# A change to a kernel

A Trainium2 kernel in raw Bass. Each change is traced through the code before it is run; then its result is given, and at the end why.

## The inputs

From the reference program:

~~~python
D_MODEL = 1024
BATCH = 1
SEQ = 512
DEPTH = 1
DEC_BATCH = 8
DEC_SEQ = 1
PAST_LEN = 4096
PAGE_SIZE = 128
D_A = D_MODEL
D_B = D_MODEL
D_C = D_MODEL
K_A = 3
K_B = 31
CHUNK = 128
C_GROUPS = 8
C_HEAD = D_C // C_GROUPS
N_BRANCH = 3
SPLIT_WIDTHS = (D_A, D_A, D_A, D_B, D_B, D_C, D_C, N_BRANCH * D_MODEL)
D_IN_TOTAL = 3 * D_A + 2 * D_B + 2 * D_C + N_BRANCH * D_MODEL
N_EXPERTS = 16
N_EXPERT_GROUPS = 4
EXPERTS_PER_GROUP = N_EXPERTS // N_EXPERT_GROUPS
TOP_K = 2
D_EXPERT = D_MODEL // 2
ALPHA = (2 * DEPTH) ** 0.25
BETA = (8 * DEPTH) ** -0.25
LN_EPS = 1e-5
kernel_name = 'parallel_conv_chunkmlp_moe_decode_step'
_drawn_inputs = setup_inputs
def setup_inputs(seed: int = 0) -> dict:
    key = jax.random.key(seed)
    ks = iter(jax.random.split(key, 40))
    f32 = jnp.float32
    def nrm(shape, scale):
        return jax.random.normal(next(ks), shape, f32) * scale
    return {
        'x_prompt': nrm((BATCH, SEQ, D_MODEL), 1.0),
        'x_sample': nrm((DEC_BATCH, DEC_SEQ, D_MODEL), 1.0),
        'state_conv_a': nrm((DEPTH, DEC_BATCH, K_A - 1, D_A), 1.0),
        'state_conv_b': nrm((DEPTH, DEC_BATCH, K_B - 1, D_B), 1.0),
        'w_in': nrm((DEPTH, D_MODEL, D_IN_TOTAL), D_MODEL ** -0.5),
        'conv_a_w': nrm((DEPTH, K_A, D_A), K_A ** -0.5),
        'w_a_out': nrm((DEPTH, D_A, D_MODEL), BETA * D_A ** -0.5),
        'conv_b_w': nrm((DEPTH, K_B, D_B), K_B ** -0.5),
        'conv_b_bias': nrm((DEPTH, D_B), 0.02),
        'norm_b_g': 1.0 + nrm((DEPTH, D_B), 0.1),
        'norm_b_b': nrm((DEPTH, D_B), 0.02),
        'w_b_out': nrm((DEPTH, D_B, D_MODEL), BETA * D_B ** -0.5),
        'v_norm_g': 1.0 + nrm((DEPTH, D_C), 0.1),
        'v_norm_b': nrm((DEPTH, D_C), 0.02),
        'w_spatial': nrm((DEPTH, C_GROUPS, CHUNK, CHUNK), CHUNK ** -0.5),
        'b_spatial': 1.0 + nrm((DEPTH, C_GROUPS, CHUNK), 0.1),
        'w_c_out': nrm((DEPTH, D_C, D_MODEL), BETA * D_C ** -0.5),
        'w_o': nrm((DEPTH, D_MODEL, D_MODEL), BETA * D_MODEL ** -0.5),
        'ln1_g': 1.0 + nrm((DEPTH, D_MODEL), 0.1),
        'ln1_b': nrm((DEPTH, D_MODEL), 0.02),
        'router_w': nrm((D_MODEL, N_EXPERTS), D_MODEL ** -0.5),
        'router_b': nrm((N_EXPERTS,), 0.01),
        'expert_w_gate': nrm((DEPTH, N_EXPERTS, D_MODEL, D_EXPERT), D_MODEL ** -0.5),
        'expert_w_up': nrm((DEPTH, N_EXPERTS, D_MODEL, D_EXPERT), D_MODEL ** -0.5),
        'expert_w_down': nrm((DEPTH, N_EXPERTS, D_EXPERT, D_MODEL), BETA * D_EXPERT ** -0.5),
        'ln2_g': 1.0 + nrm((DEPTH, D_MODEL), 0.1),
        'ln2_b': nrm((DEPTH, D_MODEL), 0.02),
    }
def setup_inputs(seed=0):
    import zlib
    import numpy as np
    out = dict(_drawn_inputs(seed))
    spreads = {}
    factors = {'norm_b_b': 8.0, 'v_norm_b': 2.778, 'ln2_b': 2.816, 'conv_b_bias': 3.829}
    for name, (base, spread) in spreads.items():
        noise = np.random.default_rng([zlib.crc32(name.encode()), seed]).standard_normal(out[name].shape)
        drawn = base * np.exp(spread * noise) if base else spread * noise
        out[name] = __import__('jax').numpy.asarray(drawn.astype(out[name].dtype))
    for name, factor in factors.items():
        out[name] = (out[name] * factor).astype(out[name].dtype)
    return out
~~~

## The kernel

This version passes the check below. Parts that the changes do not touch are left out, as marked.

~~~python
from contextlib import ExitStack
import concourse.bass as bass
from concourse import mybir
F32 = mybir.dt.float32
F32R = mybir.dt.float32r
BF16 = mybir.dt.bfloat16
I32 = mybir.dt.int32
ALU = mybir.AluOpType
ACT = mybir.ActivationFunctionType
AX = mybir.AxisListType
P = 128
D = 1024
KB = D // P
TP, TS = 512, 8
T = TP + TS
HALF = T // 2
NTB = 5
KA, KC = 3, 31
# ... lines 19 to 25 stand in the diff
R_CONVB, R_CONVA, R_BIAS, R_NBG, R_NBB, R_VG, R_VB, R_L1G, R_L1B, R_STA = 0, 31, 34, 35, 36, 37, 38, 39, 40, 41
NROWS = R_STA + 2 * TS
N_S1 = 0
N_GA = N_S1 + 6 * KB
# ... lines 30 to 33 left out
N_END = N_WO + KB
ROUNDS = [("rows", 1), ("xs", 0), ("sb0", 1), ("sb1", 0), ("ws0", 1), ("ws1", 0),
# ... lines 36 to 43 stand in the diff
class Tally:
    def __init__(self, eng, sem, start=0):
        self.eng, self.sem, self.base, self.n, self.var = eng, sem, start, 0, None
# ... lines 47 to 52 left out
    def wait(self, lag=0):
        self.eng.wait_ge(self.sem, self.value(lag))
# ... lines 55 to 59 left out
def rep(ap, axis, n):
    v = ap.unsqueeze(axis)
    shape = list(v.shape)
    shape[axis] = n
    return v.to_broadcast(shape)
def build(nc, x_prompt, x_sample, state_conv_a, state_conv_b, w_in, conv_a_w, w_a_out, conv_b_w, conv_b_bias,
          norm_b_g, norm_b_b, w_b_out, v_norm_g, v_norm_b, w_spatial, b_spatial, w_c_out, w_o, ln1_g, ln1_b,
# ... lines 67 to 73 stand in the diff
    c_out_v = w_c_out[0].rearrange("(k p) n -> p k n", p=P)
    o_v = w_o[0].rearrange("(k p) n -> p k n", p=P)
# ... lines 76 to 78 left out
    with ExitStack() as ctx:
        U = KB * T * 4
        base = (nc.sbuf_base + 31) // 32 * 32
# ... lines 82 to 89 left out
        def place(name, where, shape, dt=F32, plus=0):
            return nc.alloc_sbuf_tensor_at(name, shape, dt, offset=at[where] + plus)
        def sb(name, shape, dt=F32):
            size = 1
            for n in shape[1:]:
                size *= n
            region(name, size * (2 if dt == BF16 else 4))
            return place(name, name, shape, dt)
        def sem(name):
            return ctx.enter_context(nc.semaphore(name))
        p_hi, p_lo = place("p_hi", "P_HI", [P, KB, T], F32R), place("p_lo", "P_LO", [P, KB, T], F32R)
        q_hi, q_lo = place("q_hi", "Q_HI", [P, KB, T], F32R), place("q_lo", "Q_LO", [P, KB, T], F32R)
        x_hi, x_lo = place("x_hi", "X_HI", [P, KB, T], F32R), place("x_lo", "X_LO", [P, KB, T], F32R)
        cb = place("cb", "CB", [P, KB, T])
# ... lines 104 to 107 left out
        sq = place("sq", "Q_LO", [P, KB, T])
        sq_h = place("sq_h", "V", [P, KB, T])
# ... lines 110 to 118 left out
        sb_t = place("sb_t", "Q_LO", [P, KB, TS, KC - 1])
        w_gate = [place("w_gate0", "P_HI", [P, KB, EF]), place("w_gate1", "Q_HI", [P, KB, EF])]
# ... lines 121 to 140 stand in the diff
        w00 = sb("w00", [P, KB])
        ws_t = sb("ws_t", [P, KB, P])
        ident = sb("ident", [P, P])
        mean_w = sb("mean_w", [P, P])
        tail_b = sb("tail_b", [P, KB, 38])
        tail_a = sb("tail_a", [P, KB, 10])
        samp_b = sb("samp_b", [P, KB, TS])
# ... lines 148 to 153 stand in the diff
        tri = sb("tri", [P, P], BF16)
        ones_b = sb("ones_b", [P, P], BF16)
        id_cols = sb("id_cols", [P, NTB, 2], BF16)
        probs, oh1, oh2, t1, t2, posm = (place(f"router{i}", "b_pad", [P, NTB, E], plus=i * NTB * E * 4) for i in range(6))
        e_off, c4 = sb("e_off", [P, NTB, E]), sb("c4", [P, NTB, E])
        mb = sb("mb", [P, NTB, E], BF16)
# ... lines 160 to 168 stand in the diff
        pr = [ctx.enter_context(nc.psum_tensor(f"pr{i}", [P, 2, 512], F32)) for i in range(2)]
        work = [ctx.enter_context(nc.psum_tensor(f"work{i}", [P, 2, 512], F32)) for i in range(2)]
# ... lines 171 to 177 left out
        evacuated = sem("evacuated")
        gated = sem("gated")
# ... lines 180 to 186 stand in the diff
        v_ready = sem("v_ready")
        tails_ready = sem("tails_ready")
# ... lines 189 to 191 left out
        a_split, b_split, c_split, merged_split = sem("a_split"), sem("b_split"), sem("c_split"), sem("merged_split")
        conv_done = sem("conv_done")
        b_normed, b_sig = sem("b_normed"), sem("b_sig")
        spatial_read = sem("spatial_read")
        pos_read = sem("pos_read")
        h_pre = sem("h_pre")
        h_ready = sem("h_ready")
        h_tok_ready = sem("h_tok_ready")
        h_stored = sem("h_stored")
# ... lines 201 to 211 left out
        class Pass:
            def __init__(self, tag):
                self.onehot_ready, self.ids_mm, self.ids_ready = sem(tag + "onehot"), sem(tag + "ids_mm"), sem(tag + "ids_ready")
                self.gathered = [sem(tag + "gathered0"), sem(tag + "gathered1")]
                self.turned, self.hs_t_ready = sem(tag + "turned"), sem(tag + "hs_t")
# ... lines 217 to 220 left out
                self.silu_ready, self.u_ready, self.y_ready = sem(tag + "silu"), sem(tag + "u"), sem(tag + "y_ready")
                self.stored = [sem(tag + "stored0"), sem(tag + "stored1")]
        first, further = Pass("first_"), Pass("more_")
# ... lines 224 to 230 stand in the diff
        READ.update({f"ht{b}": (h_tok_ready, b + 1) for b in range(NTB)})
        def work_wait(eng, name):
            if BEFORE[name]:
                eng.wait_ge(*READ[BEFORE[name]])
# ... lines 235 to 238 left out
        def _(sp):
# ... lines 240 to 248 left out
            def pairs(n0, gate, out_v):
                with sp.Fori(0, KB) as o:
                    load(0, o * 2 + n0, in_v, o * P + gate)
                    load(1, o * 2 + (n0 + 1), out_v, o * P)
# ... lines 253 to 263 left out
            def expert_load(ps, s, e, which):
                dst, src, k, sems = {"gate": (w_gate, gate_v, KB, ps.gate_in), "up": (w_up, up_v, KB, ps.up_in),
                                     "down": (w_down, down_v, FB, ps.down_in)}[which]
                sp.dma_start(dst[s][:], src[:, bass.ds(e * k, k), :]).then_inc(sems[s], 16)
            def expert_pass(ps, row0, n0, ready):
                for s in range(2):
                    if s < len(ready):
                        ready[s]()
                    for which in ("gate", "up", "down"):
                        expert_load(ps, s, s, which)
                if ready:
# ... lines 275 to 281 stand in the diff
                        t = e + n0
                        for which, done in (("gate", ps.gate_done), ("up", ps.up_done), ("down", ps.down_done)):
                            sp.wait_ge(done, t + 1)
                            expert_load(ps, s, e + 2, which)
                        store(s, e, t)
                for s in range(2):
                    store(s, E - 2 + s, n0 + E - 2 + s)
# ... lines 289 to 293 left out
            def h_out():
                for b in range(NTB):
                    n = P if b < 4 else TS
                    sp.wait_ge(h_tok_ready, b + 1)
                    sp.dma_start(h_rows[b * P:b * P + n, :], h_tok[0:n, b, :]).then_inc(h_stored, 16)
            sp.sem_inc(first.stored[0], 16)
            sp.sem_inc(first.stored[1], 16)
            expert_pass(first, 0, 0, [slot0_free, slot1_free, h_out])
# ... lines 302 to 312 stand in the diff
            with sp.Else():
# ... lines 314 to 325 left out
        def _(pool):
# ... lines 327 to 337 left out
            def lower(slot, n):
                pool.wait_ge(w_rounded, n + 1)
                pool.tensor_tensor(w_lo[:, slot], raw[:, slot], w_hi[:, slot].bitcast(F32), ALU.subtract).then_inc(w_split, 1)
# ... lines 341 to 345 left out
            chain.wait()
            pool.affine_select(out=tri[:], in_=tri[:], compare_op=ALU.is_ge, fill=0.0, base=-1,
# ... lines 348 to 361 stand in the diff
                    t = e + n0
# ... lines 363 to 365 left out
                    pool.indirect_dma_start(out=hs[:, e % 2, :], out_offset=None, in_=h_rows,
                                            in_offset=bass.IndirectOffsetOnAxis(ap=ids[:, e:e + 1], axis=0)).then_inc(ps.gathered[e % 2], 16)
            pool.wait_ge(h_stored, 16 * NTB)
            gathers(first, 0)
            def finish(table):
                pool.wait_ge(y_read, 1)
                pool.wait_ge(slots_ready, 2)
                def fetch(b):
                    n = P if b < 4 else TS
                    for dst, slot in ((y_a, slot_a), (y_b, slot_b)):
                        pool.indirect_dma_start(out=dst[0:n, b % 2, :], out_offset=None, in_=table,
                                                in_offset=bass.IndirectOffsetOnAxis(ap=slot[0:n, b:b + 1], axis=0)).then_inc(y_in[b % 2], 16)
                fetch(0)
                fetch(1)
                for b in range(NTB):
                    n = P if b < 4 else TS
                    pool.wait_ge(normed, b + 1)
                    pool.tensor_tensor(fin[0:n, b % 2, :], fin[0:n, b % 2, :], ln2_rows[0:n, 0, :], ALU.mult).then_inc(fin_g, 1)
# ... lines 384 to 396 stand in the diff
            for view, r, k in ((conv_b_w[0], R_CONVB, KC), (conv_a_w[0], R_CONVA, KA), (conv_b_bias, R_BIAS, 1), (norm_b_g, R_NBG, 1),
                               (norm_b_b, R_NBB, 1), (v_norm_g, R_VG, 1), (v_norm_b, R_VB, 1), (ln1_g, R_L1G, 1), (ln1_b, R_L1B, 1),
# ... lines 399 to 436 left out
            def gate_pairs(n0, m0, count, with_b=False):
                with act.Fori(0, count // 2) as i:
                    for b in range(2):
                        mm = i * 2 + (m0 + b)
                        for s in range(2):
                            n = i * 4 + (n0 + 2 * b + s)
                            next_w(s, i * 2 + (n0 // 2 + b), n)
                            if s == 0:
                                act.wait_ge(gated, mm + 26)
                            evacuate(n, pr[s], halves(ev[2 * b + s][:]), ACT.Copy if s else ACT.Sigmoid)
                        if with_b:
                            act.wait_ge(b_normed, i * 2 + (b + 1))
                            act.activation(sig_b[:, bass.ds(i * 2 + b, 1), :], cb[:, bass.ds(i * 2 + b, 1), :], ACT.Sigmoid).then_inc(b_sig, 1)
# ... lines 450 to 463 left out
            def root(name, k):
                act.wait_ge(round_done, DONE[name])
                if k:
# ... lines 467 to 474 stand in the diff
                act.activation(vt[:, c, :].rearrange("p (h t) -> p h t", h=2), work[TILE[f"vt{c}"]][:], ACT.Copy).then_inc(vt_ready, 1)
            for i, (name, k) in enumerate((("tailB", 38), ("tailA", 10), ("tailV", 8))):
                act.wait_ge(round_done, DONE[name])
                act.activation(tails[0:k, i, :].rearrange("p (h t) -> p h t", h=2), work[TILE[name]][0:k], ACT.Copy).then_inc(tails_ready, 1)
# ... lines 479 to 484 left out
            singles(N_U, 8, 8)
# ... lines 486 to 492 stand in the diff
                n = P if b < 4 else TS
                act.wait_ge(round_done, DONE[f"ht{b}"])
                act.activation(h_tok[0:n, b, :].rearrange("p (h t) -> p h t", h=2), work[TILE[f"ht{b}"]][0:n], ACT.Copy).then_inc(h_tok_ready, 1)
            act.wait_ge(proj_done, 2 + N_END)
            act.dma_start(ln2_rows[:, 0, :], ln2_g[0].partition_broadcast(P)).then_inc(late_in, 16)
# ... lines 498 to 512 stand in the diff
                    for s in range(2):
                        expert(ps, s, i * 2 + s + n0, i + i0, True)
                for s in range(2):
                    expert(ps, s, n0 + (E - 2 + s), i0 + (E // 2 - 1), s == 0)
            act.sem_inc(first.hs_t_ready, 1)
            act.sem_inc(first.y_ready, 1)
# ... lines 519 to 525 stand in the diff
                    expert_pass(further, q * E, q * (E // 2))
# ... lines 527 to 540 left out
        def _(pe):
# ... lines 542 to 573 left out
            def project(slot, n, hi, lo):
                pe.wait_ge(w_split, n + 3)
                pe.wait_ge(evacuated, n + 1)
                for k in range(KB):
                    for w, x in ((w_hi, hi), (w_hi, lo), (w_lo, hi)):
                        for h in range(2):
                            mm = pe.matmul(pr[slot][:, h, 0:HALF], w[:, slot, k, :], x[:, k, h * HALF:(h + 1) * HALF],
                                           start=(k == 0 and w is w_hi and x is hi), stop=(k == KB - 1 and w is w_lo))
                mm.then_inc(proj_done, 1)
# ... lines 583 to 591 stand in the diff
                    project(r % 2, j * 6 + r, x_hi, x_lo)
            def pairs(n0, count, hi, lo, ready):
                with pe.Fori(0, count) as o:
                    project(0, o * 2 + n0, x_hi, x_lo)
                    pe.wait_ge(ready, KB)
                    project(1, o * 2 + (n0 + 1), hi, lo)
            def singles(n0, hi, lo):
# ... lines 599 to 615 stand in the diff
                for g in range(KB):
                    mm = pe.transpose(work[TILE[f"vt{c}"]][:, g // 4, g % 4 * P:(g % 4 + 1) * P], v[:, g, c * P:(c + 1) * P], ident[:])
                mm.then_inc(round_done, 1)
            for name, src in (("tailB", tail_b[:]), ("tailA", tail_a[:]), ("tailV", v[:, :, TP:T])):
                work_wait(pe, name)
# ... lines 621 to 625 left out
            for q in range(4):
                work_wait(pe, f"sp{q}")
                for i in range(2):
                    g = 2 * q + i
                    for c in range(4):
                        mm = pe.matmul(work[TILE[f"sp{q}"]][:, i, c * P:(c + 1) * P], vt[:, c, g * P:(g + 1) * P], ws_t[:, g, :],
                                       start=True, stop=True)
                mm.then_inc(round_done, 1)
            singles(N_U, x_hi, x_lo)
            pairs(N_GC, KB, q_hi, q_lo, c_split)
# ... lines 636 to 652 stand in the diff
                n = P if b < 4 else TS
                work_wait(pe, f"ht{b}")
                for k in range(KB):
                    mm = pe.transpose(work[TILE[f"ht{b}"]][0:n, k // 4, k % 4 * P:(k % 4 + 1) * P], m[:, k, b * P:b * P + n], ident[:])
                mm.then_inc(round_done, 1)
            pe.wait_ge(mb_ready, 1)
# ... lines 659 to 669 stand in the diff
                    pe.wait_ge(ps.y_ready, n0 + 1)
                    for s in range(2):
# ... lines 672 to 684 stand in the diff
                for h, (w, landed, done) in enumerate(((w_gate, ps.gate_in, ps.gate_done), (w_up, ps.up_in, ps.up_done))):
# ... lines 686 to 692 stand in the diff
                    turn(ps, 1 - s, t + 1, use + s)
                pe.wait_ge(ps.down_in[s], use * 16 + 16)
                pe.wait_ge(ps.u_ready, t + 1)
# ... lines 696 to 702 stand in the diff
                find_ids(ps, n0)
                turn(ps, 0, n0, i0)
                with pe.Fori(0, E // 2 - 1) as i:
                    for s in range(2):
                        expert(ps, s, i * 2 + s + n0, i + i0, True)
# ... lines 708 to 716 stand in the diff
                    expert_pass(further, q * E, q * (E // 2))
# ... lines 718 to 721 left out
        def _(dve):
            chain = Tally(dve, dve_chain)
            last = [chain]
            def do(ins, tally=chain):
                tally.inc(ins)
                last[0] = tally
            def settle():
                last[0].wait()
# ... lines 730 to 736 stand in the diff
            to_var, to_scale, to_fin = (Tally(dve, s) for s in (var_ready, scale_ready, fin_ready))
            def col(k, r):
                return par[:, bass.ds(k * NROWS + r, 1)]
            def blk(t, k, a=0, b=T):
                return t[:, bass.ds(k, 1), a:b].rearrange("p o t -> p (o t)")
# ... lines 742 to 771 left out
            def branches(j):
# ... lines 773 to 786 left out
                dve.wait_ge(evacuated, j * 6 + (5 + 3))
                settle()
                do(dve.tensor_tensor(acc_a[:], acc_a[:], ev[4][:], ALU.mult), gates)
                settle()
                do(dve.tensor_copy(blk(p_hi, j), acc_a[:]))
# ... lines 792 to 804 stand in the diff
            settle()
            looped = ((chain, 39), (gates, 3), (to(a_split), 1), (to(conv_done), 1))
# ... lines 807 to 812 left out
            def centre(name, z):
                dve.wait_ge(round_done, DONE[name])
                for h in range(2):
                    part = z[:, :, h * HALF:(h + 1) * HALF]
                    do(dve.tensor_tensor(part, part, rep(work[TILE[name]][:, h, 0:HALF], 1, KB), ALU.subtract),
# ... lines 818 to 824 stand in the diff
                do(dve.reciprocal(std[:], std[:]))
                settle()
                do(dve.tensor_tensor(z[:], z[:], rep(std[:], 1, KB), ALU.mult), to(std_used))
                settle()
            def affine(z, k, g, b, tally):
                do(dve.tensor_scalar(z[:, k, :], z[:, k, :], col(k, g), col(k, b), ALU.mult, ALU.add), tally)
            def merge(n0, o, b, how):
                dve.wait_ge(evacuated, o * 2 + (n0 + 1 + 3))
                gate, prod = ev[2 * b], ev[2 * b + 1]
                if how == "first":
                    do(dve.tensor_tensor(blk(m, o), gate[:], prod[:], ALU.mult), gates)
                    return
                do(dve.tensor_tensor(gate[:], gate[:], prod[:], ALU.mult))
                settle()
                do(dve.tensor_tensor(blk(m, o), blk(m, o), gate[:], ALU.add), gates)
                if how == "last":
                    settle()
                    split(blk(m, o), blk(q_hi, o), blk(q_lo, o), to(merged_split))
            def split(z, hi, lo, tally):
                do(dve.tensor_copy(hi, z))
# ... lines 845 to 862 stand in the diff
            for q in range(4):
                dve.wait_ge(round_done, DONE[f"sp{q}"])
# ... lines 865 to 902 left out
            for i in range(KB):
                dve.wait_ge(evacuated, N_WO + i + 3)
# ... lines 905 to 915 stand in the diff
            over_e = lambda t: rep(t[:], 2, E)
            def step(ins, tally=chain):
                do(ins, tally)
                settle()
# ... lines 920 to 927 stand in the diff
            step(dve.tensor_reduce(s_sum[:], probs[:], AX.X, ALU.add))
            step(dve.reciprocal(s_sum[:], s_sum[:]))
# ... lines 930 to 953 left out
            do(dve.tensor_tensor(s_w1[:], s_w1[:], s_sum[:], ALU.mult))
# ... lines 955 to 979 stand in the diff
            hot, cast, us = Tally(dve, first.onehot_ready), Tally(dve, first.ids_ready, 2), Tally(dve, first.u_ready)
            dve.sem_inc(first.ids_ready, 2)
# ... lines 982 to 984 left out
            for oh, out in ((oh1, slot_a), (oh2, slot_b)):
# ... lines 986 to 988 left out
                do(dve.tensor_reduce(s_slot[:], t2[:], AX.X, ALU.add))
# ... lines 990 to 1001 stand in the diff
                more = Tally(dve, more_posm)
# ... lines 1003 to 1009 stand in the diff
                        t.leave(PASSES - 1)
# ... lines 1011 to 1016 left out
            def combine(b):
# ... lines 1018 to 1026 stand in the diff
                step(dve.bn_aggr(agg[0:n, s, 0:2], stats[0:n, s].rearrange("p h c -> p (h c)")), to_var)
                dve.wait_ge(std2_ready, b + 1)
# ... lines 1029 to 1060 left out
~~~

## The check

Each version is built for the chip and then run in the instruction-level simulator with its race detector on. The run must end, and the outputs must be finite and agree with the reference within bounds. A version can fail by a data race, a semaphore race, a deadlock, NaN or inf, wrong values, a read of memory that it has not written, or a refusal by the build. The simulator fills memory that was never written with NaN and refuses most reads of bytes that still belong to an earlier tile. The race detector takes semaphore waits and drains, with what follows from them, as order. Queue order serves between TensorE's matmuls and transposes, except in the row-tile case below; on another engine it does not order a compute instruction's write after an earlier compute instruction's read, whatever the distance. It also counts as data races, when nothing orders them, two engines on one PSUM bank and 32-partition quadrant, reads included; two matmuls from different row tiles of one tiling mode into one bank and quadrant; and two Pool instructions in which different Q7 cores both read or both write the same 16 partitions, the cores being counted from each operand's start partition. A wait on an engine's compute instruction covers its earlier compute instructions. Most reads of SBUF or PSUM bytes last written under another tensor's name are refused, padding included.

## Change 1, to the kernel above

~~~diff
--- before.py
+++ after.py
@@ -19,7 +19,8 @@
 E, EF = 16, 512
 FB = EF // P
 GROUPS, PER_GROUP = 4, 4
-PASSES = 5
+C = 96
+PASSES = -(-T // C)
 ALPHA = 2.0 ** 0.25
 EPS = 1e-5
 A_BG, A_CG, A_H, B_VAL, B_GATE, C_U, C_V, G_A, G_B, G_C = (D * i for i in range(10))
@@ -36,8 +37,8 @@
           ("meanV", 0), ("varV", 0), ("meanB", 1), ("varB", 0),
           ("vt0", 1), ("vt1", 0), ("vt2", 1), ("vt3", 0), ("tailB", 1), ("tailA", 0), ("tailV", 1),
           ("sp0", 0), ("sp1", 1), ("sp2", 0), ("sp3", 1),
-          ("meanH", 0), ("varH", 0), ("logits", 1), ("ht0", 0), ("ht1", 1), ("ht2", 0), ("ht3", 1), ("ht4", 0),
-          ("pos", 1)]
+          ("meanH", 0), ("varH", 1), ("logits", 0), ("ht0", 1), ("ht1", 0), ("ht2", 1), ("ht3", 0), ("ht4", 1),
+          ("pos", 0)]
 DONE = {name: i + 1 for i, (name, _) in enumerate(ROUNDS)}
 TILE = dict(ROUNDS)
 BEFORE = {name: next((n for n, t in reversed(ROUNDS[:i]) if t == tile), None) for i, (name, tile) in enumerate(ROUNDS)}
@@ -67,7 +68,7 @@
           router_w, router_b, expert_w_gate, expert_w_up, expert_w_down, ln2_g, ln2_b,
           y_prompt, y_sample, new_a_prompt, new_b_prompt, new_a_sample, new_b_sample, new_v_sample):
     h_rows = nc.dram_tensor("h_rows", (T, D), F32, kind="Internal").ap()
-    y_rows = nc.dram_tensor("y_rows", (PASSES * E * P, D), F32, kind="Internal").ap()
+    y_rows = nc.dram_tensor("y_rows", (PASSES * E * C, D), F32, kind="Internal").ap()
     in_v = w_in[0].rearrange("(k p) n -> p k n", p=P)
     a_out_v = w_a_out[0].rearrange("(k p) n -> p k n", p=P)
     b_out_v = w_b_out[0].rearrange("(k p) n -> p k n", p=P)
@@ -121,20 +122,20 @@
         w_up = [place("w_up0", "P_HI", [P, KB, EF], plus=16384), place("w_up1", "Q_HI", [P, KB, EF], plus=16384)]
         w_down = [place("w_down0", "P_HI", [P, FB, D], plus=32768), place("w_down1", "Q_HI", [P, FB, D], plus=32768)]
         h_tok = place("h_tok", "X_LO", [P, NTB, D])
-        hs = place("hs", "X_LO", [P, 2, D], plus=NTB * D * 4)
-        hs_t = place("hs_t", "M", [P, 2, KB, P])
-        silu = place("silu", "M", [P, 2, FB, P], plus=2 * D * 4)
-        u_t = place("u_t", "M", [P, 2, FB, P], plus=3 * D * 4)
-        y_out = place("y_out", "RING", [P, 2, D])
+        hs = place("hs", "X_LO", [C, 2, D], plus=NTB * D * 4)
+        hs_t = place("hs_t", "M", [P, 2, KB, C])
+        silu = place("silu", "M", [P, 2, FB, C], plus=2 * D * 4)
+        u_t = place("u_t", "M", [P, 2, FB, C], plus=3 * D * 4)
+        y_out = place("y_out", "RING", [C, 2, D])
         ln2_rows = place("ln2_rows", "RING", [P, 2, D], plus=2 * D * 4)
-        onehot = place("onehot", "RING", [P, 2, NTB, P], BF16, plus=4 * D * 4)
+        onehot = place("onehot", "RING", [P, 2, NTB, C], BF16, plus=4 * D * 4)
         y_a = place("y_a", "P_HI", [P, 2, D])
         y_b = place("y_b", "P_HI", [P, 2, D], plus=2 * D * 4)
         fin = place("fin", "P_HI", [P, 2, D], plus=4 * D * 4)
         ev = [sb(f"ev{i}", [P, T]) for i in range(5)]
         b_pad = sb("b_pad", [P, KC - 1 + T])
         a_pad = sb("a_pad", [P, KA - 1 + T])
-        acc_b = sb("acc_b", [P, TP])
+        acc_b = sb("acc_b", [P, T])
         acc_a = sb("acc_a", [P, T])
         par = sb("par", [P, KB * NROWS])
         bs = sb("bs", [P, KB, P])
@@ -148,6 +149,8 @@
         samp_a = sb("samp_a", [P, KB, TS])
         samp_t = sb("samp_t", [P, KB, TS])
         std = sb("std", [P, T])
+        sums_b = acc_b
+        sums = acc_a
         eps_t = sb("eps_t", [P, 1])
         rw = sb("rw", [P, KB, E])
         rb = sb("rb", [P, E])
@@ -160,9 +163,9 @@
         g_m1, g_m2, g_t, g_best = (sb(f"g{i}", [P, NTB, GROUPS]) for i in range(4))
         s_max, s_sum, s_w1, s_w2, s_ps, s_t, s_slot = (sb(f"s{i}", [P, NTB]) for i in range(7))
         slot_a, slot_b = sb("slot_a", [P, NTB], I32), sb("slot_b", [P, NTB], I32)
-        ids = sb("ids", [P, E], I32)
+        ids = sb("ids", [C, E], I32)
         count_i = sb("count_i", [P, 1], I32)
-        iota = ev[0][:, 0:P]
+        iota = ev[0][:, 0:C]
         stats = sb("stats", [P, 2, 2, 6])
         agg = sb("agg", [P, 2, 4])
         assert cursor[0] <= nc.sbuf_usable_end - 64, (cursor[0], nc.sbuf_usable_end)
@@ -180,7 +183,8 @@
         round_done = sem("round_done")
         dve_chain = sem("dve_chain")
         setup_done = sem("setup_done")
-        sq_ready = sem("sq_ready")
+        summed = sem("summed")
+        h_centred, h_white, sq_h_ready = sem("h_centred"), sem("h_white"), sem("sq_h_ready")
         centred = sem("centred")
         std_ready = sem("std_ready")
         std_used = sem("std_used")
@@ -224,7 +228,7 @@
         block = ctx.enter_context(nc.Block())
         READ = {"rows": (setup_done, 1), "xs": (x_split, KB + 1), "sb0": (setup_done, 2), "sb1": (setup_done, 3),
                 "ws0": (setup_done, 4), "ws1": (setup_done, 5), "meanV": (centred, 1), "varV": (std_ready, 1),
-                "meanB": (centred, 2), "varB": (std_ready, 2), "meanH": (centred, 3), "varH": (std_ready, 3),
+                "meanB": (centred, 2), "varB": (std_ready, 2), "meanH": (h_centred, KB), "varH": (std_ready, 3),
                 "tailB": (tails_ready, 1), "tailA": (tails_ready, 2), "tailV": (tails_ready, 3), "logits": (logits_ready, 1)}
         READ.update({f"vt{c}": (vt_ready, c + 1) for c in range(4)})
         READ.update({f"sp{q}": (spatial_read, q + 1) for q in range(4)})
@@ -275,7 +279,7 @@
                     ready[2]()
                 def store(s, e, t):
                     sp.wait_ge(ps.y_ready, t + 2)
-                    sp.dma_start(y_rows[bass.ds(e * P + row0, P), :], y_out[:, s]).then_inc(ps.stored[s], 16)
+                    sp.dma_start(y_rows[bass.ds(e * C + row0, C), :], y_out[:, s]).then_inc(ps.stored[s], 16)
                 with sp.Fori(0, E // 2 - 1) as i:
                     for s in range(2):
                         e = i * 2 + s
@@ -302,11 +306,11 @@
             for s in range(2):
                 sp.wait_ge(first.stored[s], 16 * (E // 2 + 1))
             n_max = further_passes(sp)
-            with sp.If(n_max > P):
+            with sp.If(n_max > C):
                 sp.sem_inc(further.stored[0], 16)
                 sp.sem_inc(further.stored[1], 16)
                 with sp.Fori(0, PASSES - 1) as q:
-                    expert_pass(further, q * (E * P) + E * P, q * E, [])
+                    expert_pass(further, q * (E * C) + E * C, q * E, [])
                 for s in range(2):
                     sp.wait_ge(further.stored[s], 16 * (E // 2 * (PASSES - 1) + 1))
                 sp.nop()
@@ -348,14 +352,14 @@
                                pattern=[[1, P]], channel_multiplier=-1)
             pool.iota(id_cols[:, :, 0], pattern=[[P, NTB]], base=0, channel_multiplier=0, allow_small_or_imprecise_dtypes=True)
             pool.iota(id_cols[:, :, 1], pattern=[[0, NTB]], base=0, channel_multiplier=1, allow_small_or_imprecise_dtypes=True)
-            pool.iota(e_off[:], pattern=[[0, NTB], [P, E]], base=0, channel_multiplier=0, allow_small_or_imprecise_dtypes=True)
+            pool.iota(e_off[:], pattern=[[0, NTB], [C, E]], base=0, channel_multiplier=0, allow_small_or_imprecise_dtypes=True)
             pool.iota(c4[:].rearrange("p b (g i) -> p (b g) i", i=PER_GROUP), pattern=[[0, NTB * GROUPS], [-1, PER_GROUP]],
                       base=PER_GROUP, channel_multiplier=0, allow_small_or_imprecise_dtypes=True).then_inc(const_ready, 1)
             with pool.Fori(0, (N_END - N_GA) // 2) as j:
                 for s in range(2):
                     lower(s, j * 2 + (N_GA + s))
             pool.wait_ge(h_pre, KB)
-            pool.iota(iota, pattern=[[1, P]], base=0, channel_multiplier=0,
+            pool.iota(iota, pattern=[[1, C]], base=0, channel_multiplier=0,
                       allow_small_or_imprecise_dtypes=True).then_inc(const_ready, 1)
             def gathers(ps, n0):
                 for e in range(E):
@@ -384,13 +388,13 @@
                     if b + 2 < NTB:
                         fetch(b + 2)
             n_max = further_passes(pool)
-            with pool.If(n_max > P):
+            with pool.If(n_max > C):
                 pool.wait_ge(first.turned, 2 + E)
                 with pool.Fori(0, PASSES - 1) as q:
                     gathers(further, q * E)
                 finish(y_rows)
             with pool.Else():
-                finish(y_rows[0:E * P, :])
+                finish(y_rows[0:E * C, :])
         @block.scalar
         def _(act):
             act.sem_inc(evacuated, 2)
@@ -467,8 +471,9 @@
                     act.wait_ge(std_used, k)
                 act.activation(halves(std[:]), work[TILE[name]][:, :, 0:HALF], ACT.Sqrt, bias=eps_t[:]).then_inc(std_ready, 1)
             gate_pairs(N_GA, 0, 4)
+            gate_pairs(N_GA + 8, 4, 2)
             root("varV", 0)
-            gate_pairs(N_GA + 8, 4, 4)
+            gate_pairs(N_GA + 12, 6, 2)
             root("varB", 1)
             for c in range(4):
                 act.wait_ge(round_done, DONE[f"vt{c}"])
@@ -486,7 +491,14 @@
             gate_pairs(N_GC, 16, 8, with_b=True)
             gate_pairs(N_GB, 24, 8)
             singles(N_WO, 32, 8, last=True)
+            for k in range(KB):
+                act.wait_ge(h_centred, k + 1)
+                act.activation(sq_h[:, k, :], m[:, k, :], ACT.Square).then_inc(sq_h_ready, 1)
             root("varH", 2)
+            for k in range(KB):
+                act.wait_ge(h_white, k + 1)
+                act.activation(m[:, k, :], m[:, k, :], ACT.Identity, scale=par[:, k * NROWS + R_L1G:k * NROWS + R_L1G + 1],
+                               bias=par[:, k * NROWS + R_L1B:k * NROWS + R_L1B + 1]).then_inc(h_ready, 1)
             act.wait_ge(logits_ready, 1)
             act.activation(probs[:], probs[:], ACT.Exp).then_inc(exp_ready, 1)
             for b in range(NTB):
@@ -498,15 +510,15 @@
             act.dma_start(ln2_rows[:, 1, :], ln2_b[0].partition_broadcast(P)).then_inc(late_in, 16)
             def turn_in(ps, s, t):
                 act.wait_ge(ps.turned, t + 3)
-                act.activation(hs_t[:, s].rearrange("p (h k) t -> p h (k t)", h=2), work[0][:], ACT.Copy).then_inc(ps.hs_t_ready, 1)
+                act.activation(hs_t[:, s].rearrange("p (h k) t -> p h (k t)", h=2), work[0][:, :, 0:KB // 2 * C], ACT.Copy).then_inc(ps.hs_t_ready, 1)
             def expert(ps, s, t, i, ahead):
                 act.wait_ge(ps.gate_done, t + 1)
-                act.activation(silu[:, s], pr[s][:, 0, :].rearrange("p (f t) -> p f t", f=FB), ACT.Silu).then_inc(ps.silu_ready, 1)
+                act.activation(silu[:, s], pr[s][:, 0, 0:FB * C].rearrange("p (f t) -> p f t", f=FB), ACT.Silu).then_inc(ps.silu_ready, 1)
                 if ahead:
                     turn_in(ps, 1 - s, t + 1)
                 act.wait_ge(ps.down_done, t + 1)
                 act.wait_ge(ps.stored[s], i * 16 + 16)
-                act.activation(y_out[:, s].rearrange("p (h n) -> p h n", h=2), work[1][:], ACT.Copy).then_inc(ps.y_ready, 1)
+                act.activation(y_out[:, s].rearrange("p (h n) -> p h n", h=2), work[1][0:C], ACT.Copy).then_inc(ps.y_ready, 1)
             def expert_pass(ps, n0, i0):
                 turn_in(ps, 0, n0)
                 with act.Fori(0, E // 2 - 1) as i:
@@ -519,7 +531,7 @@
             act.wait_ge(mb_ready, 1)
             expert_pass(first, 0, 0)
             n_max = further_passes(act)
-            with act.If(n_max > P):
+            with act.If(n_max > C):
                 act.sem_inc(further.hs_t_ready, 1)
                 act.sem_inc(further.y_ready, 1)
                 with act.Fori(0, PASSES - 1) as q:
@@ -583,9 +595,7 @@
             def mean(name, z):
                 work_wait(pe, name)
                 for h in range(2):
-                    for k in range(KB):
-                        mm = pe.matmul(work[TILE[name]][:, h, 0:HALF], mean_w[:], z[:, k, h * HALF:(h + 1) * HALF],
-                                       start=(k == 0), stop=(k == KB - 1))
+                    mm = pe.matmul(work[TILE[name]][:, h, 0:HALF], mean_w[:], z[:, h * HALF:(h + 1) * HALF], start=True, stop=True)
                 mm.then_inc(round_done, 1)
             with pe.Fori(0, KB) as j:
                 for r in range(6):
@@ -599,17 +609,18 @@
                 with pe.Fori(0, KB // 2) as i:
                     for s in range(2):
                         project(s, i * 2 + (n0 + s), hi, lo)
+            pairs(N_GA, 3, p_hi, p_lo, a_split)
             pe.wait_ge(const_ready, 2)
-            pe.wait_ge(evacuated, N_GA + 2)
-            mean("meanV", v)
-            pairs(N_GA, 4, p_hi, p_lo, a_split)
-            pe.wait_ge(sq_ready, 1)
-            mean("varV", sq)
-            pe.wait_ge(conv_done, KB)
-            mean("meanB", cb)
-            pairs(N_GA + 8, 4, p_hi, p_lo, a_split)
-            pe.wait_ge(sq_ready, 2)
-            mean("varB", sq)
+            pe.wait_ge(summed, 1)
+            mean("meanV", sums)
+            pairs(N_GA + 6, 2, p_hi, p_lo, a_split)
+            pe.wait_ge(summed, 2)
+            mean("varV", sums)
+            pe.wait_ge(summed, 3)
+            mean("meanB", sums_b)
+            pairs(N_GA + 10, 3, p_hi, p_lo, a_split)
+            pe.wait_ge(summed, 4)
+            mean("varB", sums)
             pe.wait_ge(v_ready, KB)
             for c in range(4):
                 work_wait(pe, f"vt{c}")
@@ -636,17 +647,22 @@
             pairs(N_GB, KB, p_hi, p_lo, b_split)
             pe.wait_ge(merged_split, KB)
             singles(N_WO, q_hi, q_lo)
-            pe.wait_ge(h_pre, KB)
-            mean("meanH", m)
-            pe.wait_ge(sq_ready, 3)
-            mean("varH", sq_h)
+            pe.wait_ge(summed, 5)
+            mean("meanH", sums)
+            work_wait(pe, "varH")
+            for k in range(KB):
+                pe.wait_ge(sq_h_ready, k + 1)
+                for h in range(2):
+                    mm = pe.matmul(work[TILE["varH"]][:, h, 0:HALF], mean_w[:], sq_h[:, k, h * HALF:(h + 1) * HALF],
+                                   start=(k == 0), stop=(k == KB - 1))
+            mm.then_inc(round_done, 1)
             pe.wait_ge(late_in, 32)
             pe.wait_ge(h_ready, KB)
             work_wait(pe, "logits")
             for b in range(NTB):
                 n = P if b < 4 else TS
                 for k in range(KB):
-                    mm = pe.matmul(work[1][0:n, 0, b * E:(b + 1) * E], m[:, k, b * P:b * P + n], rw[:, k, :],
+                    mm = pe.matmul(work[0][0:n, 0, b * E:(b + 1) * E], m[:, k, b * P:b * P + n], rw[:, k, :],
                                    start=(k == 0), stop=(k == KB - 1))
             mm.then_inc(round_done, 1)
             for b in range(NTB):
@@ -659,11 +675,11 @@
             pe.wait_ge(const_ready, 3)
             work_wait(pe, "pos")
             for b in range(NTB):
-                mm = pe.matmul(work[1][:, 0, b * E:(b + 1) * E], tri[:], mb[:, b, :], start=True, stop=(b == 0))
+                mm = pe.matmul(work[0][:, 0, b * E:(b + 1) * E], tri[:], mb[:, b, :], start=True, stop=(b == 0))
                 for c in range(b):
-                    mm = pe.matmul(work[1][:, 0, b * E:(b + 1) * E], ones_b[:], mb[:, c, :], start=False, stop=(c == b - 1))
+                    mm = pe.matmul(work[0][:, 0, b * E:(b + 1) * E], ones_b[:], mb[:, c, :], start=False, stop=(c == b - 1))
             for b in range(NTB):
-                mm = pe.matmul(work[1][:, 0, NTB * E:(NTB + 1) * E], ones_b[:], mb[:, b, :], start=(b == 0), stop=(b == NTB - 1))
+                mm = pe.matmul(work[0][:, 0, NTB * E:(NTB + 1) * E], ones_b[:], mb[:, b, :], start=(b == 0), stop=(b == NTB - 1))
             mm.then_inc(round_done, 1)
             def find_ids(ps, n0):
                 with pe.Fori(0, E // 2) as i:
@@ -672,13 +688,13 @@
                         pe.wait_ge(ps.onehot_ready, i * 2 + s + n0 + 1)
                         pe.wait_ge(ps.ids_ready, i * 2 + s + n0 + 1)
                         for b in range(NTB):
-                            mm = pe.matmul(work[1][:, s, 0:2], onehot[:, s, b, :], id_cols[:, b, :], start=(b == 0), stop=(b == NTB - 1))
+                            mm = pe.matmul(work[1][0:C, s, 0:2], onehot[:, s, b, :], id_cols[:, b, :], start=(b == 0), stop=(b == NTB - 1))
                         mm.then_inc(ps.ids_mm, 1)
             def turn(ps, s, t, use):
                 pe.wait_ge(ps.gathered[s], use * 16 + 16)
                 pe.wait_ge(ps.hs_t_ready, t + 1)
                 for k in range(KB):
-                    mm = pe.transpose(work[0][:, k // 4, k % 4 * P:(k % 4 + 1) * P], hs[:, s, k * P:(k + 1) * P], ident[:])
+                    mm = pe.transpose(work[0][:, k // 4, k % 4 * C:(k % 4 + 1) * C], hs[:, s, k * P:(k + 1) * P], ident[0:C, 0:C])
                 mm.then_inc(ps.turned, 1)
             def expert(ps, s, t, use, ahead):
                 pe.wait_ge(ps.hs_t_ready, t + 2)
@@ -686,7 +702,7 @@
                     pe.wait_ge(landed[s], use * 16 + 16)
                     for f in range(FB):
                         for k in range(KB):
-                            mm = pe.matmul(pr[s][:, h, f * P:(f + 1) * P], w[s][:, k, f * P:(f + 1) * P], hs_t[:, s, k, :],
+                            mm = pe.matmul(pr[s][:, h, f * C:(f + 1) * C], w[s][:, k, f * P:(f + 1) * P], hs_t[:, s, k, :],
                                            start=(k == 0), stop=(k == KB - 1))
                     mm.then_inc(done, 1)
                 if ahead:
@@ -696,7 +712,7 @@
                 pe.wait_ge(ps.y_ready, t + 1)
                 for f in range(FB):
                     for h in range(2):
-                        mm = pe.matmul(work[1][:, h, :], u_t[:, s, f, :], w_down[s][:, f, h * 512:(h + 1) * 512],
+                        mm = pe.matmul(work[1][0:C, h, :], u_t[:, s, f, :], w_down[s][:, f, h * 512:(h + 1) * 512],
                                        start=(f == 0), stop=(f == FB - 1))
                 mm.then_inc(ps.down_done, 1)
             def expert_pass(ps, n0, i0):
@@ -708,9 +724,10 @@
                 for s in range(2):
                     expert(ps, s, n0 + (E - 2 + s), i0 + (E // 2 - 1), s == 0)
             pe.sem_inc(first.turned, 2)
+            pe.wait_ge(h_tok_ready, NTB)
             expert_pass(first, 0, 0)
             n_max = further_passes(pe)
-            with pe.If(n_max > P):
+            with pe.If(n_max > C):
                 pe.sem_inc(further.turned, 2)
                 pe.wait_ge(first.y_ready, E + 1)
                 with pe.Fori(0, PASSES - 1) as q:
@@ -730,7 +747,7 @@
             gates = Tally(dve, gated, 3)
             dve.sem_inc(gated, 3)
             tallies = {s: Tally(dve, s) for s in (setup_done, x_split, tail_cols, a_split, b_split, c_split, merged_split, conv_done,
-                                                  b_normed, centred, sq_ready, std_used, v_ready, spatial_read, h_pre, h_ready)}
+                                                  b_normed, centred, summed, h_centred, h_white, std_used, v_ready, spatial_read, h_pre)}
             def to(s):
                 return tallies[s]
             to_logits, to_mb, to_count, to_slots = (Tally(dve, s) for s in (logits_ready, mb_ready, count_ready, slots_ready))
@@ -792,13 +809,13 @@
                 do(dve.tensor_scalar(blk(cb, j, 0, TP), b_pad[:, 0:TP], col(j, R_CONVB), col(j, R_BIAS), ALU.mult, ALU.add))
                 chain.wait(1)
                 do(dve.tensor_tensor(blk(p_lo, j), acc_a[:], blk(p_hi, j).bitcast(F32), ALU.subtract), to(a_split))
-                do(dve.tensor_scalar(acc_b[:], b_pad[:, 1:1 + TP], col(j, R_CONVB + 1), None, ALU.mult))
+                do(dve.tensor_scalar(acc_b[:, 0:TP], b_pad[:, 1:1 + TP], col(j, R_CONVB + 1), None, ALU.mult))
                 for k in range(2, KC):
-                    acc = acc_b[:] if k % 2 else blk(cb, j, 0, TP)
+                    acc = acc_b[:, 0:TP] if k % 2 else blk(cb, j, 0, TP)
                     chain.wait(1)
                     do(dve.scalar_tensor_tensor(acc, b_pad[:, k:k + TP], col(j, R_CONVB + k), acc, ALU.mult, ALU.add))
                 settle()
-                do(dve.tensor_tensor(blk(cb, j, 0, TP), blk(cb, j, 0, TP), acc_b[:], ALU.add))
+                do(dve.tensor_tensor(blk(cb, j, 0, TP), blk(cb, j, 0, TP), acc_b[:, 0:TP], ALU.add))
                 do(dve.scalar_tensor_tensor(blk(cb, j, TP, T), b_pad[:, KC - 1 + TP:], col(j, R_CONVB + KC - 1), blk(samp_b, j, 0, TS),
                                             ALU.mult, ALU.add), to(conv_done))
                 settle()
@@ -818,7 +835,10 @@
                        to(centred) if h else chain)
             def squares(z, out):
                 settle()
-                do(dve.tensor_tensor(out[:], z[:], z[:], ALU.mult), to(sq_ready))
+                do(dve.tensor_tensor(out[:], z[:], z[:], ALU.mult))
+            def sum_blocks(z, out):
+                settle()
+                do(dve.tensor_reduce(out[:], z[:].rearrange("p k t -> p t k"), AX.X, ALU.add), to(summed))
             def whiten(z, k):
                 dve.wait_ge(std_ready, k)
                 settle()
@@ -845,18 +865,23 @@
                 settle()
                 do(dve.tensor_tensor(lo, z, hi.bitcast(F32), ALU.subtract), tally)
             merge(N_GA, 0, 0, "first")
+            sum_blocks(v, sums)
+            merge(N_GA, 1, 1, "first")
+            merge(N_GA, 2, 0, "first")
             centre("meanV", v)
-            merge(N_GA, 1, 1, "first")
             squares(v, sq)
-            merge(N_GA, 2, 0, "first")
             merge(N_GA, 3, 1, "first")
+            sum_blocks(sq, sums)
+            sum_blocks(cb, sums_b)
+            merge(N_GA, 4, 0, "first")
+            centre("meanB", cb)
+            squares(cb, sq)
+            merge(N_GA, 5, 1, "first")
+            dve.wait_ge(std_ready, 1)
+            sum_blocks(sq, sums)
             whiten(v, 1)
             for k in range(KB):
                 affine(v, k, R_VG, R_VB, to(v_ready))
-            merge(N_GA, 4, 0, "first")
-            centre("meanB", cb)
-            merge(N_GA, 5, 1, "first")
-            squares(cb, sq)
             merge(N_GA, 6, 0, "first")
             merge(N_GA, 7, 1, "first")
             whiten(cb, 2)
@@ -905,11 +930,18 @@
                 do(dve.scalar_tensor_tensor(m[:, i, :], x_hi[:, i, :].bitcast(F32), ALPHA, ev[2 * (i % 2)][:], ALU.mult, ALU.add), gates)
                 settle()
                 do(dve.scalar_tensor_tensor(m[:, i, :], x_lo[:, i, :].bitcast(F32), ALPHA, m[:, i, :], ALU.mult, ALU.add), to(h_pre))
-            centre("meanH", m)
-            squares(m, sq_h)
-            whiten(m, 3)
+                if i:
+                    to(h_pre).wait()
+                    do(dve.tensor_tensor(sums[:], m[:, 0, :] if i == 1 else sums[:], m[:, i, :], ALU.add), chain if i < KB - 1 else to(summed))
+            dve.wait_ge(round_done, DONE["meanH"])
             for k in range(KB):
-                affine(m, k, R_L1G, R_L1B, to(h_ready))
+                mk = m[:, k, :].rearrange("p (h t) -> p h t", h=2)
+                do(dve.tensor_tensor(mk, mk, work[TILE["meanH"]][:, :, 0:HALF], ALU.subtract), to(h_centred))
+            dve.wait_ge(std_ready, 3)
+            do(dve.reciprocal(std[:], std[:]))
+            settle()
+            for k in range(KB):
+                do(dve.tensor_tensor(m[:, k, :], m[:, k, :], std[:], ALU.mult), to(h_white))
             grp = lambda t: t[:].rearrange("p b (g i) -> p (b g) i", i=PER_GROUP)
             flat = lambda t: t[:].rearrange("p b g -> p (b g)")
             over4 = lambda t: rep(flat(t), 2, PER_GROUP)
@@ -920,8 +952,8 @@
             step(dve.memset(probs[:], 0.0))
             dve.wait_ge(late_in, 32)
             dve.wait_ge(round_done, DONE["logits"])
-            do(dve.tensor_tensor(probs[:, 0:4, :], work[1][:, 0, 0:4 * E].rearrange("p (b e) -> p b e", e=E), rep(rb[:], 1, 4), ALU.add))
-            step(dve.tensor_tensor(probs[0:TS, 4, :], work[1][0:TS, 0, 4 * E:5 * E], rb[0:TS, :], ALU.add))
+            do(dve.tensor_tensor(probs[:, 0:4, :], work[0][:, 0, 0:4 * E].rearrange("p (b e) -> p b e", e=E), rep(rb[:], 1, 4), ALU.add))
+            step(dve.tensor_tensor(probs[0:TS, 4, :], work[0][0:TS, 0, 4 * E:5 * E], rb[0:TS, :], ALU.add))
             step(dve.tensor_reduce(s_max[:], probs[:], AX.X, ALU.max))
             step(dve.tensor_tensor(probs[:], probs[:], over_e(s_max), ALU.subtract), to_logits)
             dve.wait_ge(exp_ready, 1)
@@ -955,25 +987,25 @@
             step(dve.tensor_tensor(s_w2[:], s_w2[:], s_sum[:], ALU.mult))
             pos = t1
             dve.wait_ge(round_done, DONE["pos"])
-            do(dve.tensor_copy(pos[:], work[1][:, 0, 0:NTB * E].rearrange("p (b e) -> p b e", e=E)))
-            step(dve.tensor_reduce(s_ps[:, 0:1], work[1][:, 0, NTB * E:(NTB + 1) * E], AX.X, ALU.max))
+            do(dve.tensor_copy(pos[:], work[0][:, 0, 0:NTB * E].rearrange("p (b e) -> p b e", e=E)))
+            step(dve.tensor_reduce(s_ps[:, 0:1], work[0][:, 0, NTB * E:(NTB + 1) * E], AX.X, ALU.max))
             do(dve.tensor_copy(count_i[:], s_ps[:, 0:1]), to_count)
             step(dve.tensor_tensor(posm[:], pos[:], mb[:], ALU.mult))
             step(dve.scalar_tensor_tensor(posm[:], mb[:], -1.0, posm[:], ALU.add, ALU.add))
             def find_ids(ps, n0, hot, cast):
                 for e in range(0, E, 2):
                     for s in range(2):
-                        do(dve.tensor_tensor(onehot[:, s], rep(iota, 1, NTB), rep(posm[:, :, e + s], 2, P), ALU.is_equal), hot)
+                        do(dve.tensor_tensor(onehot[:, s], rep(iota, 1, NTB), rep(posm[:, :, e + s], 2, C), ALU.is_equal), hot)
                     for s in range(2):
                         dve.wait_ge(ps.ids_mm, n0 + (e + s + 1))
                         with nc.allow_low_precision(reason="whole numbers"):
-                            do(dve.tensor_reduce(ids[:, e + s:e + s + 1], work[1][:, s, 0:2], AX.X, ALU.add), cast)
+                            do(dve.tensor_reduce(ids[:, e + s:e + s + 1], work[1][0:C, s, 0:2], AX.X, ALU.add), cast)
             def experts(ps, n0, tally):
                 def one(s, t):
                     dve.wait_ge(ps.silu_ready, t + 1)
                     dve.wait_ge(ps.up_done, t + 1)
                     do(dve.tensor_tensor(u_t[:, s].rearrange("p f t -> p (f t)"), silu[:, s].rearrange("p f t -> p (f t)"),
-                                         pr[s][:, 1, :], ALU.mult), tally)
+                                         pr[s][:, 1, 0:FB * C], ALU.mult), tally)
                 with dve.Fori(0, E // 2) as i:
                     for s in range(2):
                         one(s, i * 2 + s + n0)
@@ -990,12 +1022,16 @@
                 step(dve.tensor_reduce(s_ps[:], probs[:], AX.X, ALU.add))
                 step(dve.tensor_tensor(s_slot[:], s_slot[:], s_ps[:], ALU.add))
                 for k in range(1, PASSES):
-                    step(dve.tensor_scalar(s_t[:], s_ps[:], float(k * P), float(E * P - P), ALU.is_ge, ALU.mult))
+                    step(dve.tensor_scalar(s_t[:], s_ps[:], float(k * C), float(E * C - C), ALU.is_ge, ALU.mult))
                     step(dve.tensor_tensor(s_slot[:], s_slot[:], s_t[:], ALU.add))
                 step(dve.tensor_copy(out[:], s_slot[:]), to_slots)
+            dve.wait_ge(h_stored, 16 * NTB)
+            for b in range(NTB):
+                n = P if b < 4 else TS
+                do(dve.tensor_scalar(h_tok[0:n, b, :], h_tok[0:n, b, :], ALPHA, None, ALU.mult))
             experts(first, 0, us)
             n_max = further_passes(dve)
-            with dve.If(n_max > P):
+            with dve.If(n_max > C):
                 dve.sem_inc(further.ids_ready, 2)
                 dve.wait_ge(first.y_ready, E + 1)
                 hot, cast, us = Tally(dve, further.onehot_ready), Tally(dve, further.ids_ready, 2), Tally(dve, further.u_ready)
@@ -1003,7 +1039,7 @@
                 with dve.Fori(0, PASSES - 1) as q:
                     for t, n in ((hot, E), (cast, E), (more, 1)):
                         t.enter(q, n)
-                    do(dve.tensor_scalar(posm[:], posm[:], -float(P), None, ALU.add), more)
+                    do(dve.tensor_scalar(posm[:], posm[:], -float(C), None, ALU.add), more)
                     settle()
                     find_ids(further, q * E, hot, cast)
                     for t in (hot, cast, more):
@@ -1018,9 +1054,8 @@
                 n, s = P if b < 4 else TS, b % 2
                 dve.wait_ge(y_in[s], 32 * (b // 2) + 32)
                 a = y_a[0:n, s, :]
-                step(dve.tensor_scalar(a, a, s_w1[0:n, b:b + 1], None, ALU.mult))
+                step(dve.scalar_tensor_tensor(a, a, s_w1[0:n, b:b + 1], h_tok[0:n, b, :], ALU.mult, ALU.add))
                 step(dve.scalar_tensor_tensor(a, y_b[0:n, s, :], s_w2[0:n, b:b + 1], a, ALU.mult, ALU.add))
-                step(dve.scalar_tensor_tensor(a, h_tok[0:n, b, :], ALPHA, a, ALU.mult, ALU.add))
                 for h in range(2):
                     do(dve.bn_stats(stats[0:n, s, h, :], y_a[0:n, s, h * 512:(h + 1) * 512]))
                 settle()
~~~

### Trace

1. Hunks in order.
- `C = 96`, `PASSES = -(-T // C)` = 6.
- ROUNDS: varH on tile 1, logits 0, ht0..ht4 on 1,0,1,0,1, pos 0.
- `y_rows` is PASSES*E*C rows.
- `hs`, `hs_t`, `silu`, `u_t`, `y_out`, `onehot`, `ids`, `iota` use C; `acc_b` widens to T.
- `sums`, `sums_b` alias `acc_a`, `acc_b`.
- Semaphores: `sq_ready` becomes `summed`; `h_centred`, `h_white`, `sq_h_ready` are new; READ of meanH is `(h_centred, KB)`.
- SP: store rows and branch limit. Pool: `e_off`, `iota`, limit.
- ACT: `gate_pairs` split around `root("varV")`; Square and Identity for H; evacuations cut to C.
- PE: means from one summed block, new interleaving, varH per block, logits and pos on work[0], C-sized expert matmuls, a wait on `h_tok_ready`.
- DVE: sums, reordered merges, H normalisation, slots by C, `h_tok` scaled by ALPHA, one step fewer in `combine`.

2. Tiles. meanH (0) follows sp2: `spatial_read` 3. varH (1) follows sp3: 4. logits (0) follows meanH: `h_centred` 8, after all eight DVE reads. ht0 (1) follows varH: `std_ready` 3. ht1 (0) follows logits: `logits_ready` 1, attached after both DVE logits reads. ht2, ht3, ht4 follow ht0, ht1, ht2: `h_tok_ready` 1, 2, 3. pos (0) follows ht3: 4. The first `find_ids` writes work[1], last held by ht4; `pe.wait_ge(h_tok_ready, NTB)` closes it. `turn` overwrites pos in work[0] only after `gathered`, which needs ids that DVE makes after its pos reads. No bank is left open.

3. Does `sum_blocks(v, sums)` see all of v, now that PE's evacuated wait is gone? `merge(N_GA, 0, ...)` waits `evacuated` at N_GA+4; with the initial 2, items through N_GA+1 are evacuated, so every earlier item is. `settle()` on the gates increment covers the DVE loop's earlier instructions, including uses of `acc_a` and the writes of `cb`. The lost `conv_done` wait on PE is replaced: `summed` 3 comes from DVE, which settled before reading `cb`.

4. Reuse of `sums`. `summed` 1 (v), PE meanV, then `centre("meanV")` waits for that round, so `summed` 2 may overwrite it. The write for `summed` 4 follows `dve.wait_ge(std_ready, 1)`, which ACT gives after varV completed. `sums_b` holds `summed` 3. `squares(cb, sq)` overwrites `sq` read at `summed` 2; its settle waits on a later `centred` instruction. `centre` writes `v` or `cb` after a PE round that itself waited for the reduction reading it. The reductions are fp32, with a legal strided inner axis, and run along the free dimension.

5. Could the interleaving deadlock? N_GA is 48. PE projects 48..53 and waits `summed` 1. Merge 0 needs items 48,49; ACT has gate count 27 initially, enough for mm 0 and 1, so DVE reaches it. meanV follows; PE projects 54..57. mm=3 needs 29, reached by merge 1; merge 3 needs 55. Then `summed` 2 and 3 do not depend on another merge, and PE runs varV and meanB. Merge 4 needs 56,57, already projected; mm=4 needs 30. PE goes on with 58,59; merge 5 needs mm=5 at 31, reached by merge 3. ACT evacuates through 59 and then meets varV, already issued by PE before 58. `std_ready` 1 lets DVE produce `summed` 4. PE 62 needs 60 evacuated; mm=6 needs 32, reached by merge 4. PE 63 needs 61. Then varB runs; ACT evacuates 62,63 with mm=7 at 33 after merge 5, and `root("varB",1)` needs `std_used` 1, given by `whiten(v,1)`, which waits on nothing later. No cycle appears. The body of `next_w` is left out; its order by item is unchanged.

6. H sums. For i=1, `to(h_pre).wait()` covers m blocks 0 and 1, then sums = m0+m1. At i=2 `settle()` waits on the later gates instruction, covering the previous sums write; the same holds at i=7, which increments `summed` to 5. PE waits 5. The Trainium skill says VectorE needs a semaphore for its own read after write, and these waits supply it.

7. H centring. DVE writes m[:,k] after meanH, which waited for the last sums read. ACT squares block k at `h_centred` k+1 into `sq_h`, bytes of V. Are older readers of V finished? PE's `vt` and `tailV` reads precede meanH in its queue, and `h_centred` follows that round; DVE's own earlier reads precede too. All eight blocks of `sq_h` are written under that name before PE reads each at `sq_h_ready` k+1. start and stop bracket k for each of two separate banks.

8. Whitening. `std_ready` 3 follows all ACT squares and, through `h_centred`, DVE's centring writes. `root("varH",2)` waits `std_used` 2, exactly the two remaining whitens. The reciprocal is settled. ACT applies Identity with [P,1] scale and bias after `h_white` k+1; the Trainium skill allows per-partition pointer operands for both. `h_ready` still reaches 8, now from ACT.

9. Shapes at C=96. Transpose: [96,128] with a 96x96 identity gives [128,96]; four fill 384 of 512 columns. `hs_t` viewed as [P,2,384] matches `work[0][:, :, 0:KB // 2 * C]`. Gate: lhsT [128,128], rhs [128,96], f=3 ends at 384; silu and u read 0:384. Down: lhsT [128,96] gives [96,512] in each bank. ids: [128,96] by [128,2] gives [96,2], reduced to [96,1]; the gather fills 96 rows. `hs_t` takes 6144 bytes of an 8192-byte share.

10. Slots. For expert e, position p, pass q: eC + p + q(EC-C) = qEC + eC + (p-qC), matching `e * C + row0` with row0=(q+1)EC in the further loop. p=519 gives pass 5, the last of six; k runs 1..5. `posm` falls by C per pass. `n_max > C` is changed on all five engines printed. The body of `further_passes` is left out.

11. `h_tok` scaling. `dve.wait_ge(h_stored, 16 * NTB)` is the full count of five stores, so neither ACT's writes nor the DMA reads overlap. Can SP always reach `h_out`? It follows only the initial expert loads; Pool's gathers already need it, and DVE has issued its first-pass ids before this wait. `combine` reads `h_tok` with no adjacent settle: is the scale complete? `y_in` needs the fetch, which needs `y_read` and the stored outputs, which need down projections gated by `u_ready`, a later DVE instruction than the scaling. That chain closes it.

12. `combine`: s_w1*a + ALPHA*h, then + s_w2*y_b; same sum as before, with steps settled. `stats` still reads `y_a` after. Rows 0:8 for b=4 were scaled and are what is read.

13. Space: `acc_b` grows 32 bytes, and the semaphores by three; the totals cannot be formed from the printed lines. `ev[0]` holds `iota` after `h_pre` KB, beyond the last h read.

14. Forecast: no fault was found. The riskiest new access is `find_ids` on work[1] after ht4's move, closed by `pe.wait_ge(h_tok_ready, NTB)`; next is the in-place `h_tok` scaling, closed by the full `h_stored` count and the `u_ready` chain. The remaining doubt lies in omitted lines.

Verdict before the run: it passes the check (chance of passing: 86 in 100).

### Result

The version passed the check.

## Why change 1 passed

A near version failed with a data race:

~~~text
PsumBankConflict: PSUM bank conflict (core 0): PE WRITE(work1) and the earlier Activation READ(work1) both use PSUM bank 6, partitions 0-31, and nothing orders them: the earlier instruction is Activation instruction #294 and engine PE is only synchronized with Activation instructions through #293.
Prior Instruction I-1582 : ACT Activation wait:S[round_done]>=29 out=[dt.float32@h_tok_78_set+4096:[[5120, 8], [1, 1024]]] in=[dt.float32@work1_set:[[1024, 8], [1, 1024]], 0, 1, 0] func=ActivationFunctionType.Copy  update:S[h_tok_ready]++1
[cut]
~~~

From that version to this one:

~~~diff
--- before.py
+++ after.py
@@ -725,4 +725,5 @@
                     expert(ps, s, n0 + (E - 2 + s), i0 + (E // 2 - 1), s == 0)
             pe.sem_inc(first.turned, 2)
+            pe.wait_ge(h_tok_ready, NTB)
             expert_pass(first, 0, 0)
             n_max = further_passes(pe)
~~~

The change swaps the tiles of the rounds from varH to pos: ht4 moves from work[0] to work[1], and pos from work[1] to work[0]. PE's wait before pos covers ht3, hence `h_tok_ready` 4, not ACT's copy of ht4, the fifth. The first `find_ids` matmuls then write `work[1][0:C, s, 0:2]`; their onehots need DVE's read of pos, which does not wait for that copy. The added `pe.wait_ge(h_tok_ready, NTB)` orders them.

The near version lacks only this line. Its message names an Activation copy waiting for `round_done` 29, which is DONE of ht4, with 8 partitions out at element offset 4096, block 4. PE is synchronized only through #293, likely ht3's copy. The PE instruction is not named; likely it is the first id matmul with s = 0.

In the kernel before the change, work[1] held pos before `find_ids`, and DVE read pos before making the onehots. ht4 in work[0] was followed by `turn`, behind `gathered` and so behind the five stores that follow ACT's copies.

The deciding rule, two engines unordered on one PSUM bank and quadrant, comes from the check, the message and the Trainium skill's PSUM page, where it is a hardware error.

The trace in hindsight. The forecast was right. Step 2 decided it: it follows the tile map to "work[1], last held by ht4" and closes it with the added wait, the very line the near version lacks; step 14 ranks it first. Step 11 rests partly on left-out lines: DVE's call of `find_ids` for the first pass and the increment of `y_read` are not printed. Step 5 assumes `next_w`, and step 10 `further_passes`, whose bodies are not printed. The pass settles the doubt about the space, and those about deadlock and the reuse of `sums` for this simulator run only; passes beyond the first, if the inputs never branch there, are not run.

To carry over. When a change reassigns which PSUM tile each round uses, recheck the first later writer of each tile outside the round table: its waits must cover the last reader of the new occupant, not the old one.
